# A change to a kernel

A Trainium2 kernel in Tile. Each change is traced through the code before it is run; then its result is given, and at the end why.

## The reference

~~~python
import jax, jax.numpy as jnp
from jax import lax
import numpy as np
D_MODEL = 2048
BATCH = 1
SEQ = 256
DEPTH = 2
GRID_W = 64
HEAD_DIM = 128
NA_HEADS = D_MODEL // HEAD_DIM
NA_WIN_ROWS = 8
NA_WIN_COLS = 16
DIL_GROUPS = ((128, 1), (512, 4), (2048, 16))
DIL_HEADS = 8
ROPE_THETA = 500000.0
ROPE_DIM = HEAD_DIM // 4
D_FF = 4 * D_MODEL
N_MIXERS = 2
BLOCK_Q = 128
EPS = 1e-6
NEG = -1e30
kernel_name = "hybrid_natten_dilated_encoder"
def rms_norm(x, g):
    xf = x.astype(jnp.float32)
    y = xf * lax.rsqrt(jnp.mean(xf * xf, axis=-1, keepdims=True) + EPS)
    return (y * g.astype(jnp.float32)).astype(x.dtype)
def sq_relu_mlp(h, w1, w2):
    return jnp.square(jax.nn.relu(h @ w1)) @ w2
def neighbourhood_attention(h, w_qkv, rpb, w_o):
    B, T, _ = h.shape
    rows = T // GRID_W
    kh = min(NA_WIN_ROWS, rows)
    kw = NA_WIN_COLS
    qkv = (h @ w_qkv).reshape(B, rows, GRID_W, 3, NA_HEADS, HEAD_DIM)
    q = qkv[:, :, :, 0] * (HEAD_DIM ** -0.5)
    k = qkv[:, :, :, 1]
    v = qkv[:, :, :, 2]
    cols = np.arange(GRID_W)
    col_start = np.clip(cols - kw // 2, 0, GRID_W - kw)
    col_mask = (cols[None, :] >= col_start[:, None]) & (cols[None, :] < col_start[:, None] + kw)
    col_idx = np.clip(cols[None, :] - cols[:, None] + NA_WIN_COLS - 1, 0, 2 * NA_WIN_COLS - 2)
    rpb_cols = rpb[:, :, col_idx].transpose(0, 2, 1, 3)
    mask = jnp.asarray(col_mask)[:, None, :]
    def one_row(r):
        rs = jnp.clip(r - kh // 2, 0, rows - kh)
        q_r = lax.dynamic_index_in_dim(q, r, axis=1, keepdims=False)
        k_r = lax.dynamic_slice_in_dim(k, rs, kh, axis=1)
        v_r = lax.dynamic_slice_in_dim(v, rs, kh, axis=1)
        row_off = rs + jnp.arange(kh) - r
        bias = jnp.take(rpb_cols, row_off + NA_WIN_ROWS - 1, axis=2)
        s = jnp.einsum('bqhd,brwhd->bhqrw', q_r, k_r).astype(jnp.float32)
        s = s + bias.astype(jnp.float32)[None]
        s = jnp.where(mask, s, NEG)
        p = jax.nn.softmax(s, axis=(-2, -1))
        return jnp.einsum('bhqrw,brwhd->bqhd', p.astype(v.dtype), v_r)
    out = lax.map(one_row, jnp.arange(rows))
    out = out.transpose(1, 0, 2, 3, 4).reshape(B, T, NA_HEADS * HEAD_DIM)
    return out @ w_o
def apply_partial_rotary(x, cos, sin):
    half = ROPE_DIM // 2
    x1 = x[..., :half]
    x2 = x[..., half:ROPE_DIM]
    return jnp.concatenate([x1 * cos - x2 * sin, x2 * cos + x1 * sin, x[..., ROPE_DIM:]], axis=-1)
def banded_attention(q, k, v, half):
    L, hd = q.shape[-2], q.shape[-1]
    lead = q.shape[:-2]
    nl = len(lead)
    qb = min(BLOCK_Q, L)
    nb = -(-L // qb)
    pad = nb * qb - L
    qp = jnp.pad(q, [(0, 0)] * nl + [(0, pad), (0, 0)]).reshape(*lead, nb, qb, hd)
    kp = jnp.pad(k, [(0, 0)] * nl + [(half, half + pad), (0, 0)])
    vp = jnp.pad(v, [(0, 0)] * nl + [(half, half + pad), (0, 0)])
    idx = np.arange(nb)[:, None] * qb + np.arange(qb + 2 * half)[None, :]
    kb = jnp.take(kp, idx, axis=-2)
    vb = jnp.take(vp, idx, axis=-2)
    qpos = np.arange(nb)[:, None] * qb + np.arange(qb)[None, :]
    kpos = idx - half
    valid = ((np.abs(kpos[:, None, :] - qpos[:, :, None]) <= half)
             & (kpos[:, None, :] >= 0) & (kpos[:, None, :] < L))
    s = jnp.einsum('...nqd,...nkd->...nqk', qp, kb).astype(jnp.float32)
    s = jnp.where(jnp.asarray(valid), s, NEG)
    lse = jax.nn.logsumexp(s, axis=-1)
    p = jnp.exp(s - lse[..., None])
    o = jnp.einsum('...nqk,...nkd->...nqd', p.astype(v.dtype), vb)
    o = o.reshape(*lead, nb * qb, hd)[..., :L, :]
    lse = lse.reshape(*lead, nb * qb)[..., :L]
    return o, lse
def dilated_attention(h, w_qkv, w_o):
    B, T, _ = h.shape
    G = len(DIL_GROUPS)
    qkv = (h @ w_qkv).reshape(B, T, G, 3, DIL_HEADS, HEAD_DIM)
    pos = jnp.arange(T, dtype=jnp.float32)
    inv_freq = ROPE_THETA ** (-jnp.arange(0, ROPE_DIM, 2, dtype=jnp.float32) / ROPE_DIM)
    ang = pos[:, None] * inv_freq[None, :]
    cos = jnp.cos(ang)[:, None, :].astype(h.dtype)
    sin = jnp.sin(ang)[:, None, :].astype(h.dtype)
    outs, lses = [], []
    for g, (window, dil) in enumerate(DIL_GROUPS):
        L = T // dil
        n_side = (window // 2) // dil
        def split(t):
            return t.reshape(B, L, dil, DIL_HEADS, HEAD_DIM).transpose(0, 3, 2, 1, 4)
        q = apply_partial_rotary(qkv[:, :, g, 0], cos, sin) * (HEAD_DIM ** -0.5)
        k = apply_partial_rotary(qkv[:, :, g, 1], cos, sin)
        v = qkv[:, :, g, 2]
        o, lse = banded_attention(split(q), split(k), split(v), n_side)
        outs.append(o.transpose(0, 3, 2, 1, 4).reshape(B, T, DIL_HEADS, HEAD_DIM))
        lses.append(lse.transpose(0, 3, 2, 1).reshape(B, T, DIL_HEADS))
    wts = jax.nn.softmax(jnp.stack(lses, axis=0), axis=0)
    o = jnp.einsum('gbth,gbthd->bthd', wts.astype(h.dtype), jnp.stack(outs, axis=0))
    return o.reshape(B, T, DIL_HEADS * HEAD_DIM) @ w_o
def setup_inputs(seed: int = 0) -> dict:
    key = jax.random.key(seed)
    ks = jax.random.split(key, 16)
    f32 = jnp.float32
    G = len(DIL_GROUPS)
    def w(k, shape, fan_in):
        return jax.random.normal(k, shape, f32) * (fan_in ** -0.5)
    def gain(k):
        return 1.0 + 0.02 * jax.random.normal(k, (D_MODEL,), f32)
    return {
        "x": jax.random.normal(ks[0], (BATCH, SEQ, D_MODEL), f32),
        "na_norm": gain(ks[1]),
        "na_wqkv": w(ks[2], (D_MODEL, 3 * NA_HEADS * HEAD_DIM), D_MODEL),
        "na_rpb": 0.1 * jax.random.normal(ks[3], (NA_HEADS, 2 * NA_WIN_ROWS - 1, 2 * NA_WIN_COLS - 1), f32),
        "na_wo": w(ks[4], (NA_HEADS * HEAD_DIM, D_MODEL), NA_HEADS * HEAD_DIM),
        "ffn0_norm": gain(ks[5]),
        "ffn0_w1": w(ks[6], (D_MODEL, D_FF), D_MODEL),
        "ffn0_w2": w(ks[7], (D_FF, D_MODEL), D_FF),
        "dil_norm": gain(ks[8]),
        "dil_wqkv": w(ks[9], (D_MODEL, G * 3 * DIL_HEADS * HEAD_DIM), D_MODEL),
        "dil_wo": w(ks[10], (DIL_HEADS * HEAD_DIM, D_MODEL), DIL_HEADS * HEAD_DIM),
        "ffn1_norm": gain(ks[11]),
        "ffn1_w1": w(ks[12], (D_MODEL, D_FF), D_MODEL),
        "ffn1_w2": w(ks[13], (D_FF, D_MODEL), D_FF),
        "final_norm": gain(ks[14]),
    }
def reference(x, na_norm, na_wqkv, na_rpb, na_wo, ffn0_norm, ffn0_w1, ffn0_w2,
              dil_norm, dil_wqkv, dil_wo, ffn1_norm, ffn1_w1, ffn1_w2, final_norm):
    mixer_norms = (na_norm, dil_norm)
    ffns = ((ffn0_norm, ffn0_w1, ffn0_w2), (ffn1_norm, ffn1_w1, ffn1_w2))
    for i in range(DEPTH):
        m = i % N_MIXERS
        hn = rms_norm(x, mixer_norms[m])
        if m == 0:
            x = x + neighbourhood_attention(hn, na_wqkv, na_rpb, na_wo)
        else:
            x = x + dilated_attention(hn, dil_wqkv, dil_wo)
        g, w1, w2 = ffns[i]
        x = x + sq_relu_mlp(rms_norm(x, g), w1, w2)
    return rms_norm(x, final_norm)
_drawn_inputs = setup_inputs
def setup_inputs(seed=0):
    import zlib
    import numpy as np
    out = dict(_drawn_inputs(seed))
    spreads = {}
    factors = {'na_norm': 7.214,
     'na_rpb': 2.717,
     'ffn0_norm': 2.935,
     'dil_norm': 8.0,
     'ffn1_norm': 12.824,
     'final_norm': 7.816}
    for name, (base, spread) in spreads.items():
        noise = np.random.default_rng([zlib.crc32(name.encode()), seed]).standard_normal(out[name].shape)
        drawn = base * np.exp(spread * noise) if base else spread * noise
        out[name] = __import__('jax').numpy.asarray(drawn.astype(out[name].dtype))
    for name, factor in factors.items():
        out[name] = (out[name] * factor).astype(out[name].dtype)
    return out
~~~

## The kernel

This version passes the check below. Parts that the changes do not touch are left out, as marked.

~~~python
from contextlib import ExitStack
import concourse.bass as bass
import concourse.tile as tile
from concourse import mybir
from concourse.masks import make_identity
from concourse._compat import with_exitstack
F32 = mybir.dt.float32
F32R = mybir.dt.float32r
AF = mybir.ActivationFunctionType
ALU = mybir.AluOpType
AX = mybir.AxisListType
P = 128
T = 256
D = 2048
KT = D // P
NB = D // 512
HD = 128
DFF = 8192
EPS = 1e-6
SCALE = HD ** -0.5
GRID_W = 64
ROWS = T // GRID_W
RPB = 15 * 31
class Step:
    def __init__(self, src, quarters):
        self.src = src
        self.quarters = quarters
        self.evac = []
        self.tasks = [[] for _ in range(4)]
        self.post = []
@with_exitstack
def tile_encoder(ctx: ExitStack, tc: tile.TileContext, ins, out):
    nc = tc.nc
    const = ctx.enter_context(tc.tile_pool(name="const", bufs=1))
    wpool = ctx.enter_context(tc.tile_pool(name="wpool", bufs=3))
    hlpool = ctx.enter_context(tc.tile_pool(name="hlpool", bufs=4))
    big = ctx.enter_context(tc.tile_pool(name="big", bufs=9))
    mid = ctx.enter_context(tc.tile_pool(name="mid", bufs=9))
    tmp = ctx.enter_context(tc.tile_pool(name="tmp", bufs=2))
    small = ctx.enter_context(tc.tile_pool(name="small", bufs=4))
    ps_acc = ctx.enter_context(tc.tile_pool(name="ps_acc", bufs=3, space=bass.MemoryType.PSUM))
    ps_misc = ctx.enter_context(tc.tile_pool(name="ps_misc", bufs=2, space=bass.MemoryType.PSUM))
    ctx.enter_context(tc.manual_schedule())
    x = const.tile([P, 2, D], F32, name="x")
    ident = const.tile([P, P], F32, name="ident")
    make_identity(nc, ident)
    warm = const.tile([P, 1], F32, name="warm")
    nc.vector.memset(warm, 1.0)
    nc.scalar.copy(warm, warm)
    gT = const.tile([P, 4, KT], F32, name="gT")
    namask = const.tile([P, GRID_W], F32, name="namask")
    rope_c = const.tile([32, T], F32, name="rope_c")
    rope_s = const.tile([32, T], F32, name="rope_s")
    x_in = ins["x"].rearrange("(t p) d -> p t d", p=P)
    steps = []
    def load(i):
        if i >= len(steps):
            return
        s = steps[i]
        s.w = wpool.tile([P, 4, 512], F32, name="w", tag="w")
        s.hi, s.lo = [None] * 2, [None] * 2
        if i:
            nc.sync.dma_start(s.w, s.src)
    def load_half(i, u):
        nc.sync.dma_start(steps[i].w[:, 2 * u:2 * u + 2, :], steps[i].src[:, 2 * u:2 * u + 2, :])
    def prep(i, u):
        if i >= len(steps):
            return
        s = steps[i]
        hi = hlpool.tile([P, 2, 512], F32R, name="wh", tag="wh")
        lo = hlpool.tile([P, 2, 512], F32R, name="wl", tag="wl")
        part = s.w[:, 2 * u:2 * u + 2, :]
        if i:
            split(hi, lo, part)
        else:
            for a in range(2):
                split(hi[:, a], lo[:, a], part[:, a])
        s.hi[u], s.lo[u] = hi, lo
    def block(w, k, c):
        return w[4 * k * P:4 * (k + 1) * P, c:c + 512].rearrange("(a p) n -> p a n", p=P)
    def split(dst_hi, dst_lo, src):
        nc.scalar.copy(dst_hi, src)
        nc.vector.tensor_tensor(out=dst_lo, in0=src, in1=dst_hi.bitcast(F32), op=ALU.subtract)
    def three(o, left, right, start, stop):
        nc.tensor.matmul(o, left[0], right[0], start=start, stop=False)
        nc.tensor.matmul(o, left[0], right[1], start=False, stop=False)
        nc.tensor.matmul(o, left[1], right[0], start=False, stop=stop)
    def gemm_cols(w, col, xT, nk, done):
        acc = {}
        made = []
        for k in range(nk):
            def quarter(s, n, k=k):
                if k == 0:
                    if s is steps[0]:
                        n = (0, 2, 1, 3)[n]
                    if n % 2 == 0:
                        acc[n // 2] = ps_acc.tile([P, 2, 512], F32, name="acc", tag="acc")
                    js, parts = range(n // 2 * 2, n // 2 * 2 + 2), range(n % 2 * 2, n % 2 * 2 + 2)
                else:
                    js, parts = range(4), (n,)
                for j in js:
                    o = acc[j // 2][:, j % 2, :]
                    cs = slice(j * P, (j + 1) * P)
                    for a in parts:
                        xt = xT[k][:, a]
                        first = k == 0 and a == 0
                        last = k == nk - 1 and a == 3
                        nc.tensor.matmul(o, s.hi[a // 2][:, a % 2, cs], xt.rearrange("p h t -> p (h t)"),
                                         start=first, stop=False)
                        nc.tensor.matmul(o[:, :T], s.lo[a // 2][:, a % 2, cs], xt[:, 0, :],
                                         start=False, stop=last)
            s = Step(block(w, k, col), quarter)
            steps.append(s)
            made.append(s)
        for j in range(2):
            def ev(j=j):
                b = tmp.tile([P, 2, T], F32, name="b", tag="b", bufs=2)
                nc.scalar.copy(b, acc[j][:, :, T:])
                z = tmp.tile([P, 2, T], F32, name="z", tag="z", bufs=2)
                nc.vector.tensor_tensor(out=z, in0=acc[j][:, :, :T], in1=b, op=ALU.add)
                acc[("z", j)] = z
            made[-1].evac.append(ev)
        made[-1].post.append(lambda: done([acc[("z", j)] for j in range(2)]))
        return made
    def products(o, s, xt, a, ts_, start, stop):
        xh, xl = xt[:, a, 0, ts_], xt[:, a, 1, ts_]
        wh, wl = s.hi[a // 2][:, a % 2, :], s.lo[a // 2][:, a % 2, :]
        nc.tensor.matmul(o, xh, wh, start=start, stop=False)
        nc.tensor.matmul(o, xh, wl, start=False, stop=False)
        nc.tensor.matmul(o, xl, wh, start=False, stop=stop)
    def gemm_rows(w, col, xT, ks, acc, first_k, last_k, apart=False):
        made = []
        for k in ks:
            def quarter(s, a, k=k):
                if k == first_k and a == 0:
                    tiles = [ps_acc.tile([P, 2, 512], F32, name="acc", tag="acc") for _ in range(1 + apart)]
                    for tb in range(2):
                        acc[tb] = tiles[tb * apart][:, tb, :]
                for tb in range(2):
                    products(acc[tb], s, xT[k], a, slice(tb * P, (tb + 1) * P),
                             k == first_k and a == 0, k == last_k and a == 3)
            s = Step(block(w, k, col), quarter)
            steps.append(s)
            made.append(s)
        return made
    class Norm:
        def __init__(self, n, perm):
            self.n, self.perm = n, perm
            self.xT = [None] * NB
            self.ss = small.tile([P, 2, NB], F32, name="ss", tag="ss", bufs=2)
        def squares(self, c):
            for tb in range(2):
                junk = tmp.tile([P, 512], F32, name="junk", tag="p", bufs=5)
                nc.scalar.activation(junk, x[:, tb, c * 512:(c + 1) * 512], AF.Square,
                                     accum_out=self.ss[:, tb, c:c + 1])
        def transposes(self, c, half):
            self.tp = ps_misc.tile([P, 2, T], F32, name="misc", tag="misc")
            for a in range(2):
                kt = 4 * c + 2 * half + a
                for tb in range(2):
                    nc.tensor.transpose(self.tp[:, a, tb * P:(tb + 1) * P], x[:, tb, kt * P:(kt + 1) * P], ident)
        def parts(self, c, half):
            if half == 0:
                self.xT[c] = big.tile([P, 4, 2, T], F32R, name="xT", tag="big")
            xT = self.xT[c]
            for which, a in [(which, 2 * half + a) for which in ("hi", "lo") for a in range(2)]:
                src = self.tp[:, a % 2, :]
                hi, lo = xT[:, a, 0, :], xT[:, a, 1, :]
                if self.perm:
                    src = src.rearrange("p (j s r) -> p r s j", s=4, r=4)
                    hi = hi.rearrange("p (r s j) -> p r s j", s=4, r=4)
                    lo = lo.rearrange("p (r s j) -> p r s j", s=4, r=4)
                g = gT[:, self.n, 4 * c + a:4 * c + a + 1]
                if which == "hi":
                    nc.scalar.activation(hi, src, AF.Copy, scale=g)
                elif self.perm:
                    gx = tmp.tile([P, T], F32, name="gx", tag="p", bufs=5)
                    nc.vector.tensor_scalar(out=gx.rearrange("p (r s j) -> p r s j", s=4, r=4), in0=src,
                                            scalar1=g, scalar2=None, op0=ALU.mult)
                    nc.vector.tensor_tensor(out=xT[:, a, 1, :], in0=gx, in1=xT[:, a, 0, :].bitcast(F32),
                                            op=ALU.subtract)
                else:
                    nc.vector.scalar_tensor_tensor(out=lo, in0=src, scalar=g, in1=hi.bitcast(F32),
                                                   op0=ALU.mult, op1=ALU.subtract)
        def rstd(self):
            r = rsqrt_mean(self.ss)
            self.r = r
            self.rw = tmp.tile([P, 2, P], F32, name="rw", tag="p", bufs=5)
            nc.vector.tensor_copy(self.rw, r.unsqueeze(2).to_broadcast([P, 2, P]))
        def rows(self):
            self.bc_ps = ps_misc.tile([P, 2, T], F32, name="misc", tag="misc")
            for tb in range(2):
                nc.tensor.matmul(self.bc_ps[:, 0, tb * P:(tb + 1) * P], self.rw[:, tb, :], ident,
                                 start=True, stop=True)
        def rows_out(self):
            self.bc = small.tile([P, T], F32, name="rbc", tag="rbc", bufs=2)
            src, dst = self.bc_ps[:, 0, :], self.bc
            if self.perm:
                src = src.rearrange("p (j s r) -> p r s j", s=4, r=4)
                dst = dst.rearrange("p (r s j) -> p r s j", s=4, r=4)
            nc.vector.tensor_copy(dst, src)
        def cols(self):
            self.r_ps = ps_misc.tile([P, 2, T], F32, name="misc", tag="misc")
            for tb in range(2):
                nc.tensor.matmul(self.r_ps[:, 0, 2 * tb:2 * tb + 2], self.bc[:, tb * P:(tb + 1) * P],
                                 ident[:, 0:2], start=True, stop=True)
        def cols_out(self):
            self.r = small.tile([P, 2], F32, name="rstd", tag="rstd", bufs=2)
            nc.vector.tensor_copy(self.r, self.r_ps[:, 0, 0:4].rearrange("p (t u) -> p t u", u=2)[:, :, 0])
    def rsqrt_mean(ss):
        a = small.tile([P, 2], F32, name="ms", tag="ms", bufs=2)
        nc.vector.tensor_reduce(out=a, in_=ss, op=ALU.add, axis=AX.X)
        nc.vector.tensor_scalar(out=a, in0=a, scalar1=1.0 / D, scalar2=EPS, op0=ALU.mult, op1=ALU.add)
        r = small.tile([P, 2], F32, name="rstd", tag="rstd", bufs=2)
        nc.scalar.sqrt(r, a)
        nc.vector.reciprocal(r, r)
        u = small.tile([P, 2], F32, name="ru", tag="ru", bufs=2)
        nc.vector.tensor_tensor(out=u, in0=r, in1=r, op=ALU.mult)
        nc.vector.tensor_tensor(out=u, in0=u, in1=a, op=ALU.mult)
        nc.vector.tensor_scalar(out=u, in0=u, scalar1=-0.5, scalar2=1.5, op0=ALU.mult, op1=ALU.add)
        nc.vector.tensor_tensor(out=r, in0=r, in1=u, op=ALU.mult)
        return r
    def add_rows(made, col_block, acc, norm, chunk_done):
        cs = slice(col_block * 512, (col_block + 1) * 512)
        if norm is not None and norm() in fin and col_block == NB - 1:
            return
        for tb in range(2):
            made[-1].evac.append(lambda tb=tb: nc.vector.tensor_tensor(
                out=x[:, tb, cs], in0=x[:, tb, cs], in1=acc[tb], op=ALU.add))
        if norm is not None:
            made[-1].post.append(lambda: norm().squares(col_block))
        if chunk_done is not None:
            chunk_done(made[-1], col_block)
    later = []
    late = []
    def run_late():
        if late:
            late.pop(0)()
    fin = []
    def at(i, pe=None, post=None, quarter=1):
        later.append((i, pe, post, quarter))
    def pending_norm(get):
        def chunk_done(step, c):
            i = steps.index(step)
            for half in range(2):
                at(i + 1, lambda half=half: get().transposes(c, half), lambda half=half: get().parts(c, half),
                   quarter=1 + half)
            if c == NB - 1:
                at(i, None, lambda: get().rstd())
                at(i + 2, lambda: get().rows(), lambda: get().rows_out())
                if get().perm:
                    at(i + 3, lambda: get().cols(), lambda: get().cols_out())
        return chunk_done
    norms = [Norm(0, False), None, None, None]
    n0 = norms[0]
    na_oT = [None] * 4
    rpb = ins["rpb"]
    def split_v(acc, r):
        hi = mid.tile([P, 2, 512], F32R, name="v", tag="mid")
        lo = mid.tile([P, 2, 512], F32R, name="v", tag="mid")
        for tb in range(2):
            nc.scalar.activation(hi[:, tb, :], acc[tb], AF.Copy, scale=r[:, tb:tb + 1])
        for tb in range(2):
            nc.vector.scalar_tensor_tensor(out=lo[:, tb, :], in0=acc[tb], scalar=r[:, tb:tb + 1],
                                           in1=hi[:, tb, :].bitcast(F32), op0=ALU.mult, op1=ALU.subtract)
        return hi, lo
    class NaHeads:
        def __init__(self, c):
            self.c = c
        def load_bias(self, h):
            if h == 0:
                self.bias = big.tile([P, 4, 6, GRID_W], F32, name="bias", tag="big")
            for e in range(2):
                nc.sync.dma_start(self.bias[e * GRID_W:(e + 1) * GRID_W, h],
                                  bass.AP(rpb.tensor, (self.c * 4 + h) * RPB + (5 - e) * 31 - 48,
                                          [[1, GRID_W], [31, 6], [1, GRID_W]]))
        def mask_bias(self):
            v = self.bias.rearrange("p h o c -> p (h o) c")
            nc.vector.tensor_tensor(out=v, in0=v, in1=namask.unsqueeze(1).to_broadcast([P, 24, GRID_W]),
                                    op=ALU.add)
        def qk(self, which):
            t = [mid.tile([P, 4, T], F32R, name="qk", tag="mid") for _ in range(2)]
            setattr(self, which, t)
            scale = SCALE if which == "q" else 1.0
            def done(zs):
                for z in zs:
                    nc.vector.scalar_tensor_tensor(
                        out=z, in0=z, scalar=scale, in1=n0.bc.unsqueeze(1).to_broadcast([P, 2, T]),
                        op0=ALU.mult, op1=ALU.mult)
                for j, z in enumerate(zs):
                    split(t[0][:, 2 * j:2 * j + 2, :], t[1][:, 2 * j:2 * j + 2, :], z)
            return done
        def v_out(self, acc):
            self.v = split_v(acc, n0.r)
        def s1_pe(self, h):
            s = ps_misc.tile([P, 2, T], F32, name="misc", tag="misc")
            self.s = s
            for tb in range(2):
                three(s[:, tb, :], [q[:, h, tb * P:(tb + 1) * P] for q in self.q],
                      [k[:, h, :] for k in self.k], True, True)
        def s1_post(self, h):
            p = tmp.tile([P, 2, T], F32, name="p", tag="p", bufs=5)
            for tb in range(2):
                nc.vector.tensor_tensor(out=p[:, tb, :].rearrange("p (r c) -> p r c", c=GRID_W),
                                        in0=self.s[:, tb, :].rearrange("p (r c) -> p r c", c=GRID_W),
                                        in1=self.bias[:, h, 2 - 2 * tb:6 - 2 * tb, ::-1], op=ALU.add)
            softmax(p)
            setattr(self, f"p{h}", p)
        def s2_pe(self, h):
            pt = ps_misc.tile([P, 2, T], F32, name="misc", tag="misc")
            self.pt = pt
            p = getattr(self, f"p{h}")
            for kt in range(2):
                for tb in range(2):
                    nc.tensor.transpose(pt[:, kt, tb * P:(tb + 1) * P], p[:, tb, kt * P:(kt + 1) * P], ident)
        def s2_post(self, h):
            t = [tmp.tile([P, 2, T], F32R, name="pT", tag="p", bufs=5) for _ in range(2)]
            split(t[0], t[1], self.pt)
            setattr(self, f"pT{h}", t)
        def s3_pe(self, h):
            o = ps_misc.tile([P, 2, T], F32, name="misc", tag="misc")
            self.o = o
            pT = getattr(self, f"pT{h}")
            for kt in range(2):
                three(o[:, 0, :], [v[:, kt, h * P:(h + 1) * P] for v in self.v], [t[:, kt, :] for t in pT],
                      kt == 0, kt == 1)
        def s3_post(self, h):
            if na_oT[self.c] is None:
                na_oT[self.c] = big.tile([P, 4, 2, T], F32R, name="oT", tag="big")
            t = na_oT[self.c]
            split(t[:, h, 0, :], t[:, h, 1, :], self.o[:, 0, :])
    def softmax(p):
        m = small.tile([P, 2], F32, name="m", tag="m")
        nc.vector.tensor_reduce(out=m, in_=p, op=ALU.max, axis=AX.X, negate=True)
        z = small.tile([P, 2], F32, name="sum", tag="sum")
        for tb in range(2):
            nc.scalar.activation(p[:, tb, :], p[:, tb, :], AF.Exp, bias=m[:, tb:tb + 1],
                                 accum_out=z[:, tb:tb + 1])
        nc.vector.reciprocal(z, z)
        for tb in range(2):
            nc.vector.tensor_scalar(out=p[:, tb, :], in0=p[:, tb, :], scalar1=z[:, tb:tb + 1], scalar2=None,
                                    op0=ALU.mult)
    wqkv = ins["na_wqkv"]
    NA_TASKS = ("s1", 0), ("s1", 1), ("s2", 0), ("s1", 2), ("s3", 0), ("s2", 1), ("s1", 3), ("s3", 1), \
        ("s2", 2), ("s3", 2), ("s2", 3), ("s3", 3)
    for c in range(4):
        H = NaHeads(c)
# ... lines 348 to 354 left out
        acc = {}
# ... lines 356 to 359 left out
        for n, (task, h) in enumerate(NA_TASKS):
            at(i + 1 + n, lambda H=H, h=h, task=task: getattr(H, task + "_pe")(h),
               lambda H=H, h=h, task=task: getattr(H, task + "_post")(h))
    def rows_apart(pair, xT, acc, finish):
        for tb, s in enumerate(pair):
            def quarter(s, n, tb=tb):
                for a in (n % 2 * 2, n % 2 * 2 + 1):
                    products(acc[tb], pair[n // 2], xT[2 + n // 2], a, slice(tb * P, (tb + 1) * P),
                             False, n == 3 and a == 3)
            s.quarters = quarter
            s.evac.append(lambda tb=tb: finish(tb, acc))
    def out_rows(w, xT, nk, norm, chunk_done, order=None):
        accs = [{} for _ in range(NB)]
        last = norm is not None and norm() in fin
        order = order or [(c, k) for c in range(NB) for k in range(nk)]
        for c, k in order:
            made = gemm_rows(w, c * 512, xT, [k], accs[c], 0, nk - 1, apart=last and c == NB - 1)
            if k == nk - 1:
                add_rows(made, c, accs[c], norm, chunk_done)
        if last:
            rows_apart(steps[-2:], xT, accs[-1], fin[0].finish)
    def begin_norm(n, perm):
        norms[n] = Norm(n, perm)
        return pending_norm(lambda: norms[n])
    out_rows(ins["na_wo"], na_oT, 4, lambda: norms[1], begin_norm(1, False),
             [(c, k) for c in range(3) for k in range(3)] + [(c, 3) for c in range(3)] + [(3, k) for k in range(4)])
    def ffn(norm, w1, w2, next_norm, next_done):
        for g in range(4):
            hT = [None] * 4
            for c in range(4):
                def done(zs, c=c, hT=hT):
                    t = hT[c] = big.tile([P, 4, 2, T], F32R, name="hT", tag="big")
                    for z in zs:
                        nc.vector.scalar_tensor_tensor(
                            out=z, in0=z, scalar=0.0, in1=norm.bc.unsqueeze(1).to_broadcast([P, 2, T]),
                            op0=ALU.max, op1=ALU.mult)
                        nc.scalar.activation(z, z, AF.Square)
                    for j, z in enumerate(zs):
                        split(t[:, 2 * j:2 * j + 2, 0, :], t[:, 2 * j:2 * j + 2, 1, :], z)
                gemm_cols(w1, (4 * g + c) * 512, norm.xT, 4, done)
            w2g = w2[g * D:(g + 1) * D, :]
            last = g == 3
            out_rows(w2g, hT, 4, next_norm if last else None, next_done if last else None)
# ... lines 403 to 406 left out
    def make_rope():
        dm = mid.tile([P, 2, 512], F32, name="dmask", tag="mid")
        nc.scalar.dma_start(dm, ins["dmask"].rearrange("p (t k) -> p t k", t=2))
        rope["mask"] = dm
        for which, scale in (("q", SCALE), ("k", 1.0)):
            a = tmp.tile([P, T], F32, name="ra", tag="ra" + which, bufs=1)
            b = tmp.tile([32, T], F32, name="rb", tag="rb" + which, bufs=1)
            nc.vector.tensor_scalar(out=a, in0=n2.bc, scalar1=scale, scalar2=None, op0=ALU.mult)
            nc.vector.tensor_tensor(out=b, in0=a[:32], in1=rope_s, op=ALU.mult)
            nc.vector.tensor_tensor(out=a[:32], in0=a[:32], in1=rope_c, op=ALU.mult)
            rope[which] = (a, b)
    SWAP = [(i + 16) % 32 for i in range(32)]
    class DilHeads:
        def __init__(self, hh):
            self.hh = hh
            self.q, self.k, self.v, self.sc = {}, {}, {}, {}
        def qk(self, which, g):
            dt = F32R if g == 0 else F32
            t = [mid.tile([P, 4, T], dt, name="qk", tag="mid") for _ in range(2 if g == 0 else 1)]
            getattr(self, which)[g] = t
            a, b = rope[which]
            def turn(j, z):
                o = z if g == 0 else t[0][:, 2 * j:2 * j + 2, :]
                sh = tmp.tile([32, 2, T], F32, name="sh", tag="p", bufs=5)
                nc.vector.stream_shuffle(sh, z[:32], SWAP)
                nc.vector.tensor_tensor(out=sh, in0=sh, in1=b.unsqueeze(1).to_broadcast([32, 2, T]), op=ALU.mult)
                nc.vector.tensor_tensor(out=o, in0=z, in1=a.unsqueeze(1).to_broadcast([P, 2, T]), op=ALU.mult)
                nc.vector.tensor_tensor(out=o[:32], in0=o[:32], in1=sh, op=ALU.add)
            def parts(j, z):
                if g == 0:
                    split(t[0][:, 2 * j:2 * j + 2, :], t[1][:, 2 * j:2 * j + 2, :], z)
            def done(zs):
                late.append(lambda: turn(0, zs[0]))
                late.append(lambda: [turn(1, zs[1]), parts(0, zs[0])])
                late.append(lambda: parts(1, zs[1]))
            return done
        def v_out(self, g, acc):
            if g == 0:
                self.v[g] = split_v(acc, n2.r)
                return
            t = mid.tile([P, 2, 512], F32, name="v", tag="mid")
            self.v[g] = t
            for tb in range(2):
                nc.scalar.activation(t[:, tb, :], acc[tb], AF.Copy, scale=n2.r[:, tb:tb + 1])
        def s1_pe(self, h, g):
            s = ps_misc.tile([P, 2, T], F32, name="misc", tag="misc")
            self.s = s
            n = T if g == 0 else P
            for tb in range(2):
                blk = slice(tb * P, (tb + 1) * P)
                keys = slice(0, T) if g == 0 else blk
                q, k = [t[:, h, blk] for t in self.q[g]], [t[:, h, keys] for t in self.k[g]]
                if g == 0:
                    three(s[:, tb, :], q, k, True, True)
                else:
                    nc.tensor.matmul(s[:, tb, :n], q[0], k[0], start=True, stop=True)
        def s1_post(self, h, g):
            if h % 2 == 0 and g == 0:
                self.sc[h // 2] = big.tile([P, 2, 2, 512], F32, name="sc", tag="big")
            p = self.sc[h // 2][:, h % 2]
            ks = (slice(0, 256), slice(256, 384), slice(384, 512))[g]
            n = T if g == 0 else P
            nc.vector.tensor_tensor(out=p[:, :, ks], in0=self.s[:, :, :n], in1=rope["mask"][:, :, ks], op=ALU.add)
            if g == 2:
                softmax(p)
        def s2_pe(self, h):
            p = self.sc[h // 2][:, h % 2]
            self.pt = [ps_misc.tile([P, 2, T], F32, name="misc", tag="misc") for _ in range(2)]
            for tb in range(2):
                blk = slice(tb * P, (tb + 1) * P)
                for kt in range(2):
                    nc.tensor.transpose(self.pt[0][:, kt, blk], p[:, tb, kt * P:(kt + 1) * P], ident)
                for g in (1, 2):
                    nc.tensor.transpose(self.pt[1][:, g - 1, blk], p[:, tb, (g + 1) * P:(g + 2) * P], ident)
        def s2_post(self, h):
            pT = mid.tile([P, 4, T], F32R, name="dpT", tag="mid")
            hi, lo = pT[:, 0:2, :], pT[:, 2:4, :]
            t = tmp.tile([P, 2, T], F32, name="dpTd", tag="p", bufs=5)
            split(hi, lo, self.pt[0])
            nc.scalar.copy(t, self.pt[1])
            setattr(self, f"pT{h}", (hi, lo, t))
        def s3_pe(self, h):
            o = ps_misc.tile([P, 2, T], F32, name="misc", tag="misc")
            self.o = o
            hi, lo, pT = getattr(self, f"pT{h}")
            hs = slice(h * P, (h + 1) * P)
            for kt in range(2):
                three(o[:, 0, :], [v[:, kt, hs] for v in self.v[0]], [hi[:, kt, :], lo[:, kt, :]], kt == 0, False)
            for g in (1, 2):
                for tb in range(2):
                    blk = slice(tb * P, (tb + 1) * P)
                    nc.tensor.matmul(o[:, 0, blk], self.v[g][:, tb, hs], pT[:, g - 1, blk], start=False,
                                     stop=(g == 2 and tb == 1))
        def s3_post(self, h):
            if dil_oT[self.hh] is None:
                dil_oT[self.hh] = big.tile([P, 4, 2, T], F32R, name="oT", tag="big")
            t = dil_oT[self.hh]
            src = self.o[:, 0, :].rearrange("p (r s j) -> p j s r", r=4, s=4)
            hi = t[:, h, 0, :].rearrange("p (j s r) -> p j s r", r=4, s=4)
            lo = t[:, h, 1, :].rearrange("p (j s r) -> p j s r", r=4, s=4)
            nc.scalar.copy(hi, src)
            nc.vector.tensor_tensor(out=lo, in0=src, in1=hi.bitcast(F32), op=ALU.subtract)
    wd = ins["dil_wqkv"]
    at(len(steps) + 2, None, make_rope)
    for hh in range(2):
        H = DilHeads(hh)
# ... lines 513 to 533 left out
    class Final:
        perm = False
        def __init__(self):
            self.ss = small.tile([P, 2, NB], F32, name="ss", tag="ss", bufs=2)
            self.part = small.tile([P, 2], F32, name="part", tag="part", bufs=1)
            self.o_v = out.rearrange("(t p) d -> p t d", p=P)
        def load(self):
            self.g = big.tile([P, D], F32, name="gf", tag="big")
            nc.scalar.dma_start(self.g, ins["final_norm"].to_broadcast([P, D]))
        def halve(self):
            nc.vector.tensor_scalar(out=self.g, in0=self.g, scalar1=-0.5, scalar2=None, op0=ALU.mult)
        def square(self, c, tb):
            cs = slice(c * 512, (c + 1) * 512)
            junk = tmp.tile([P, 512], F32, name="junk", tag="p", bufs=5)
            nc.scalar.activation(junk, x[:, tb, cs], AF.Square, accum_out=self.ss[:, tb, c:c + 1])
        def times_gain(self, c, tb):
            cs = slice(c * 512, (c + 1) * 512)
            nc.vector.tensor_tensor(out=x[:, tb, cs], in0=x[:, tb, cs], in1=self.g[:, cs], op=ALU.mult)
        def squares(self, c):
            for tb in range(2):
                self.square(c, tb)
                self.times_gain(c, tb)
            if c == NB - 2:
                nc.vector.tensor_reduce(out=self.part, in_=self.ss[:, :, :NB - 1], op=ALU.add, axis=AX.X)
                nc.vector.tensor_scalar(out=self.part, in0=self.part, scalar1=1.0 / D, scalar2=EPS,
                                        op0=ALU.mult, op1=ALU.add)
        def finish(self, tb, acc):
            cs = slice((NB - 1) * 512, D)
            nc.vector.tensor_tensor(out=x[:, tb, cs], in0=x[:, tb, cs], in1=acc[tb], op=ALU.add)
            self.square(NB - 1, tb)
            ms = small.tile([P, 1], F32, name="fms", tag="fms", bufs=2)
            nc.vector.tensor_scalar(out=ms, in0=self.ss[:, tb, NB - 1:], scalar1=1.0 / D,
                                    scalar2=self.part[:, tb:tb + 1], op0=ALU.mult, op1=ALU.add)
            r = small.tile([P, 1], F32, name="fr", tag="fr", bufs=2)
            nc.scalar.sqrt(r, ms)
            nc.vector.reciprocal(r, r)
            u = small.tile([P, 1], F32, name="fu", tag="fu", bufs=2)
            nc.vector.scalar_tensor_tensor(out=u, in0=r, scalar=ms, in1=r, op0=ALU.mult, op1=ALU.mult)
            nc.vector.scalar_tensor_tensor(out=r, in0=u, scalar=-3.0, in1=r, op0=ALU.add, op1=ALU.mult)
            for c in range(NB):
                cs = slice(c * 512, (c + 1) * 512)
                if c == 0:
                    nc.vector.tensor_scalar(out=x[:, tb, cs], in0=x[:, tb, cs], scalar1=r, scalar2=None,
                                            op0=ALU.mult)
                elif c == NB - 1:
                    nc.vector.scalar_tensor_tensor(out=x[:, tb, cs], in0=x[:, tb, cs], scalar=r, in1=self.g[:, cs],
                                                   op0=ALU.mult, op1=ALU.mult)
                else:
                    nc.scalar.activation(x[:, tb, cs], x[:, tb, cs], AF.Copy, scale=r)
                nc.sync.dma_start(self.o_v[:, tb, cs], x[:, tb, cs])
    fin.append(Final())
    at(len(steps) + 100, None, fin[0].load)
    at(len(steps) + 104, None, fin[0].halve)
    ffn(norms[3], ins["ffn1_w1"], ins["ffn1_w2"], lambda: fin[0], None)
    for i, pe, post, q in later:
        if pe is None:
            steps[i].post.append(post)
        else:
            steps[i].tasks[q].append((pe, post))
    def load_x(begin, end):
        nc.sync.dma_start(x[:, :, begin:end], x_in[:, :, begin:end])
    nc.scalar.dma_start(gT, ins["gains"].rearrange("p (n k) -> p n k", k=KT))
    load(0)
    for u in range(2):
        load_x(256 * u, 256 * (u + 1))
        load_half(0, u)
    load_x(512, 1024)
    load(1)
    load_x(1024, 1536)
    load(2)
    load_x(1536, 2048)
    nc.scalar.dma_start(namask, ins["namask"])
    nc.scalar.dma_start(rope_c, ins["rope_c"])
    nc.scalar.dma_start(rope_s, ins["rope_s"])
    for half in range(2):
        n0.transposes(0, half)
        n0.parts(0, half)
        prep(0, half)
    load(3)
    for c in range(1, 4):
        for half in range(2):
            steps[c - 1].tasks[int(c > 1) + half].insert(0, (lambda c=c, half=half: n0.transposes(c, half),
                                                lambda c=c, half=half: n0.parts(c, half)))
    for c in range(NB):
        steps[(0, 1, 1, 2)[c]].post.append(lambda c=c: n0.squares(c))
    steps[2].post.append(n0.rstd)
    steps[3].tasks[3].append((n0.rows, n0.rows_out))
    for i, s in enumerate(steps):
        if i == 1:
            load(4)
        for n in range(4):
            s.quarters(s, n)
            for pe, post in s.tasks[n]:
                pe()
            if n == 1 and i > 2:
                prep(i + 2, 0)
            for pe, post in s.tasks[n]:
                post()
            if n == 1:
                run_late()
            if i == 0 and n in (1, 2):
                prep(1, n - 1)
            if i in (1, 2) and n == 2:
                prep(i + 2, 0)
        for f in s.evac:
            f()
        if i == 0:
            prep(2, 0)
        prep(i + 2, 1)
        load(i + 5)
        for f in s.post:
            f()
        run_late()
        if i < len(steps) - 2:
            s.w = s.hi = s.lo = None
_WEIGHTS = ["na_wqkv", "na_wo", "ffn0_w1", "ffn0_w2", "dil_wqkv", "dil_wo", "ffn1_w1", "ffn1_w2"]
def _constants():
    import numpy as np
    c = np.arange(GRID_W)
    start = np.clip(c - 8, 0, GRID_W - 16)
    ok = (c[None, :] >= start[:, None]) & (c[None, :] < start[:, None] + 16)
    na = np.where(ok, 0.0, -1e30).astype(np.float32)[:, ::-1]
    na = np.ascontiguousarray(np.concatenate([na, na], axis=0))
    i = np.arange(T)
    tok = (i // 64) + 4 * ((i // 16) % 4) + 16 * (i % 16)
    dm = np.full((T, 512), -1e30, np.float32)
    dm[:, :256][np.abs(tok[:, None] - tok[None, :]) <= 64] = 0.0
    for tb in range(2):
        q = tok[tb * P:(tb + 1) * P]
        for n, dil in ((0, 4), (1, 16)):
            same = (q[:, None] % dil) == (q[None, :] % dil)
            dm[tb * P:(tb + 1) * P, 256 + n * P:256 + (n + 1) * P][same] = 0.0
    dm = np.ascontiguousarray(dm.reshape(2, P, 512).transpose(1, 0, 2).reshape(P, 1024))
    inv = np.float32(500000.0) ** (-np.arange(0, 32, 2, dtype=np.float32) / np.float32(32))
    ang = tok.astype(np.float32)[None, :] * inv.astype(np.float32)[:, None]
    cos, sin = np.cos(ang).astype(np.float32), np.sin(ang).astype(np.float32)
    return {
        "namask": na,
        "dmask": dm,
        "rope_c": np.ascontiguousarray(np.concatenate([cos, cos], axis=0)),
        "rope_s": np.ascontiguousarray(np.concatenate([-sin, sin], axis=0)),
    }
def kernel(**inputs):
    import numpy as np
    import concourse.bacc as bacc
    from concourse.bass_utils import run_bass_kernel_spmd
    data = {name: np.ascontiguousarray(inputs[name]) for name in _WEIGHTS}
    data["x"] = np.ascontiguousarray(inputs["x"]).reshape(T, D)
    gains = [np.asarray(inputs[n]).reshape(KT, P).T for n in ("na_norm", "ffn0_norm", "dil_norm", "ffn1_norm")]
    data["gains"] = np.ascontiguousarray(np.concatenate(gains, axis=1))
    data["final_norm"] = np.ascontiguousarray(inputs["final_norm"]).reshape(1, D)
    data["rpb"] = np.ascontiguousarray(np.asarray(inputs["na_rpb"])[:, :, ::-1]).reshape(16, RPB)
    data.update(_constants())
    nc = bacc.Bacc("TRN2", target_bir_lowering=False, num_devices=1)
    ins = {
        name: nc.dram_tensor(f"in_{name}_dram", a.shape, mybir.dt.from_np(a.dtype), kind="ExternalInput").ap()
        for name, a in data.items()
    }
    out = nc.dram_tensor("out_0_dram", (T, D), F32, kind="ExternalOutput").ap()
    with tile.TileContext(nc) as tc:
        tile_encoder(tc, ins, out)
    r = run_bass_kernel_spmd(nc, [{f"in_{name}_dram": a for name, a in data.items()}], core_ids=[0])
    return r.results[0]["out_0_dram"].reshape(1, T, D)
~~~

## The check

Each version is built for the chip and then run in the instruction-level simulator with its race detector on. The run must end, and the outputs must be finite and agree with the reference within bounds. A version can fail by a data race, a semaphore race, a deadlock, NaN or inf, wrong values, a read of memory that it has not written, or a refusal by the build. The simulator fills memory that was never written with NaN and refuses most reads of bytes that still belong to an earlier tile. Tile gives a tile its slot at its first write; tiles of one tag take their slots in the order in which the code first writes them, while other ready work may be reordered; a deadlock over slots is found when the kernel is built.

## Change 1, to the kernel above

~~~diff
--- before.py
+++ after.py
@@ -44,9 +44,8 @@
     x = const.tile([P, 2, D], F32, name="x")
     ident = const.tile([P, P], F32, name="ident")
     make_identity(nc, ident)
-    warm = const.tile([P, 1], F32, name="warm")
+    warm = tmp.tile([P, 512], mybir.dt.bfloat16, name="warm", tag="p", bufs=5)
     nc.vector.memset(warm, 1.0)
-    nc.scalar.copy(warm, warm)
     gT = const.tile([P, 4, KT], F32, name="gT")
     namask = const.tile([P, GRID_W], F32, name="namask")
     rope_c = const.tile([32, T], F32, name="rope_c")
@@ -61,21 +60,17 @@
         s.hi, s.lo = [None] * 2, [None] * 2
         if i:
             nc.sync.dma_start(s.w, s.src)
-    def load_half(i, u):
-        nc.sync.dma_start(steps[i].w[:, 2 * u:2 * u + 2, :], steps[i].src[:, 2 * u:2 * u + 2, :])
+    def load_part(i, rows):
+        nc.sync.dma_start(steps[i].w[:, rows], steps[i].src[:, rows])
     def prep(i, u):
         if i >= len(steps):
             return
         s = steps[i]
         hi = hlpool.tile([P, 2, 512], F32R, name="wh", tag="wh")
         lo = hlpool.tile([P, 2, 512], F32R, name="wl", tag="wl")
-        part = s.w[:, 2 * u:2 * u + 2, :]
+        s.hi[u], s.lo[u] = hi, lo
         if i:
-            split(hi, lo, part)
-        else:
-            for a in range(2):
-                split(hi[:, a], lo[:, a], part[:, a])
-        s.hi[u], s.lo[u] = hi, lo
+            split(hi, lo, s.w[:, 2 * u:2 * u + 2, :])
     def block(w, k, c):
         return w[4 * k * P:4 * (k + 1) * P, c:c + 512].rearrange("(a p) n -> p a n", p=P)
     def split(dst_hi, dst_lo, src):
@@ -90,14 +85,13 @@
         made = []
         for k in range(nk):
             def quarter(s, n, k=k):
+                js, parts = range(4), (n,)
                 if k == 0:
-                    if s is steps[0]:
-                        n = (0, 2, 1, 3)[n]
-                    if n % 2 == 0:
-                        acc[n // 2] = ps_acc.tile([P, 2, 512], F32, name="acc", tag="acc")
-                    js, parts = range(n // 2 * 2, n // 2 * 2 + 2), range(n % 2 * 2, n % 2 * 2 + 2)
-                else:
-                    js, parts = range(4), (n,)
+                    if s is not steps[0]:
+                        js, parts = range(n // 2 * 2, n // 2 * 2 + 2), range(n % 2 * 2, n % 2 * 2 + 2)
+                    for j in js:
+                        if j % 2 == 0 and parts[0] == 0:
+                            acc[j // 2] = ps_acc.tile([P, 2, 512], F32, name="acc", tag="acc")
                 for j in js:
                     o = acc[j // 2][:, j % 2, :]
                     cs = slice(j * P, (j + 1) * P)
@@ -212,14 +206,52 @@
         nc.vector.tensor_reduce(out=a, in_=ss, op=ALU.add, axis=AX.X)
         nc.vector.tensor_scalar(out=a, in0=a, scalar1=1.0 / D, scalar2=EPS, op0=ALU.mult, op1=ALU.add)
         r = small.tile([P, 2], F32, name="rstd", tag="rstd", bufs=2)
+        rsqrt(r, a, small.tile([P, 2], F32, name="ru", tag="ru", bufs=2))
+        return r
+    def rsqrt(r, a, u):
         nc.scalar.sqrt(r, a)
         nc.vector.reciprocal(r, r)
-        u = small.tile([P, 2], F32, name="ru", tag="ru", bufs=2)
         nc.vector.tensor_tensor(out=u, in0=r, in1=r, op=ALU.mult)
         nc.vector.tensor_tensor(out=u, in0=u, in1=a, op=ALU.mult)
         nc.vector.tensor_scalar(out=u, in0=u, scalar1=-0.5, scalar2=1.5, op0=ALU.mult, op1=ALU.add)
         nc.vector.tensor_tensor(out=r, in0=r, in1=u, op=ALU.mult)
-        return r
+    class FirstNorm(Norm):
+        def __init__(self):
+            self.n, self.perm = 0, False
+            self.xT, self.src = [None] * NB, [None] * NB
+        def load(self, c, rows=slice(0, 4)):
+            if self.src[c] is None:
+                self.src[c] = mid.tile([P, 4, T], F32, name="xs", tag="mid")
+            nc.sync.dma_start(self.src[c][:, rows],
+                              ins["xT"].rearrange("p (c a t) -> p c a t", c=NB, a=4)[:, c, rows])
+        def part(self, c, a):
+            if a == 0:
+                self.xT[c] = big.tile([P, 4, 2, T], F32R, name="xT", tag="big")
+            hi, lo = self.xT[c][:, a, 0, :], self.xT[c][:, a, 1, :]
+            g = gT[:, 0, 4 * c + a:4 * c + a + 1]
+            nc.scalar.activation(hi, self.src[c][:, a], AF.Copy, scale=g)
+            nc.vector.scalar_tensor_tensor(out=lo, in0=self.src[c][:, a], scalar=g, in1=hi.bitcast(F32),
+                                           op0=ALU.mult, op1=ALU.subtract)
+        def squares(self, c):
+            sq = mid.tile([P, 4, T], F32, name="sq", tag="mid")
+            nc.scalar.square(sq, self.src[c])
+            if c:
+                nc.vector.tensor_tensor(out=self.sum, in0=self.sum, in1=sq, op=ALU.add)
+            else:
+                self.sum = sq
+        def ones(self):
+            self.one = tmp.tile([P, P], F32, name="ones", tag="p", bufs=5)
+            nc.vector.memset(self.one, 1.0)
+        def rows(self):
+            self.ss_ps = ps_misc.tile([P, 2, T], F32, name="misc", tag="misc")
+            for a in range(4):
+                nc.tensor.matmul(self.ss_ps[:, 0, :], self.one, self.sum[:, a], start=(a == 0), stop=(a == 3))
+        def rows_out(self):
+            self.bc = small.tile([P, T], F32, name="rbc", tag="rbc", bufs=2)
+            ms = tmp.tile([P, T], F32, name="ms", tag="p", bufs=5)
+            nc.vector.tensor_scalar(out=ms, in0=self.ss_ps[:, 0, :], scalar1=1.0 / D, scalar2=EPS,
+                                    op0=ALU.mult, op1=ALU.add)
+            rsqrt(self.bc, ms, tmp.tile([P, T], F32, name="ru", tag="p", bufs=5))
     def add_rows(made, col_block, acc, norm, chunk_done):
         cs = slice(col_block * 512, (col_block + 1) * 512)
         if norm is not None and norm() in fin and col_block == NB - 1:
@@ -251,7 +283,7 @@
                 if get().perm:
                     at(i + 3, lambda: get().cols(), lambda: get().cols_out())
         return chunk_done
-    norms = [Norm(0, False), None, None, None]
+    norms = [FirstNorm(), None, None, None]
     n0 = norms[0]
     na_oT = [None] * 4
     rpb = ins["rpb"]
@@ -585,39 +617,46 @@
     at(len(steps) + 100, None, fin[0].load)
     at(len(steps) + 104, None, fin[0].halve)
     ffn(norms[3], ins["ffn1_w1"], ins["ffn1_w2"], lambda: fin[0], None)
+    def load_x(c):
+        nc.sync.dma_start(x[:, :, c * 512:(c + 1) * 512], x_in[:, :, c * 512:(c + 1) * 512])
+    for c in range(NB):
+        at(6 + c, None, lambda c=c: load_x(c))
+        if c:
+            at(c - 1, lambda: None, lambda c=c: [n0.part(c, a) for a in range(4)], quarter=0)
+        at(max(c - 1, 0), None, lambda c=c: n0.squares(c))
+    at(2, None, n0.ones)
+    at(3, n0.rows, n0.rows_out, quarter=3)
+    at(5, n0.cols, n0.cols_out)
     for i, pe, post, q in later:
         if pe is None:
             steps[i].post.append(post)
         else:
             steps[i].tasks[q].append((pe, post))
-    def load_x(begin, end):
-        nc.sync.dma_start(x[:, :, begin:end], x_in[:, :, begin:end])
     nc.scalar.dma_start(gT, ins["gains"].rearrange("p (n k) -> p n k", k=KT))
+    nc.scalar.copy(warm[:, :1], warm[:, :1])
     load(0)
-    for u in range(2):
-        load_x(256 * u, 256 * (u + 1))
-        load_half(0, u)
-    load_x(512, 1024)
-    load(1)
-    load_x(1024, 1536)
-    load(2)
-    load_x(1536, 2048)
+    n0.load(0, slice(0, 1))
+    load_part(0, slice(0, 1))
+    n0.load(0, slice(1, 4))
+    load_part(0, slice(1, 2))
+    load_part(0, slice(2, 4))
+    for c in range(1, NB):
+        n0.load(c)
+        if c < 3:
+            load(c)
     nc.scalar.dma_start(namask, ins["namask"])
     nc.scalar.dma_start(rope_c, ins["rope_c"])
     nc.scalar.dma_start(rope_s, ins["rope_s"])
-    for half in range(2):
-        n0.transposes(0, half)
-        n0.parts(0, half)
-        prep(0, half)
+    idle = ps_misc.tile([P, 2, T], F32, name="misc", tag="misc")
+    for _ in range(8):
+        nc.tensor.matmul(idle.rearrange("p a t -> p (a t)"), warm[:, :P], warm, start=True, stop=True)
+    prep(0, 0)
+    prep(0, 1)
+    s = steps[0]
+    for a in range(4):
+        n0.part(0, a)
+        split(s.hi[a // 2][:, a % 2], s.lo[a // 2][:, a % 2], s.w[:, a])
     load(3)
-    for c in range(1, 4):
-        for half in range(2):
-            steps[c - 1].tasks[int(c > 1) + half].insert(0, (lambda c=c, half=half: n0.transposes(c, half),
-                                                lambda c=c, half=half: n0.parts(c, half)))
-    for c in range(NB):
-        steps[(0, 1, 1, 2)[c]].post.append(lambda c=c: n0.squares(c))
-    steps[2].post.append(n0.rstd)
-    steps[3].tasks[3].append((n0.rows, n0.rows_out))
     for i, s in enumerate(steps):
         if i == 1:
             load(4)
@@ -625,16 +664,14 @@
             s.quarters(s, n)
             for pe, post in s.tasks[n]:
                 pe()
-            if n == 1 and i > 2:
+            if i == 0 and n in (1, 2):
+                prep(1, n - 1)
+            elif n == 1:
                 prep(i + 2, 0)
             for pe, post in s.tasks[n]:
                 post()
             if n == 1:
                 run_late()
-            if i == 0 and n in (1, 2):
-                prep(1, n - 1)
-            if i in (1, 2) and n == 2:
-                prep(i + 2, 0)
         for f in s.evac:
             f()
         if i == 0:
@@ -679,6 +716,7 @@
     from concourse.bass_utils import run_bass_kernel_spmd
     data = {name: np.ascontiguousarray(inputs[name]) for name in _WEIGHTS}
     data["x"] = np.ascontiguousarray(inputs["x"]).reshape(T, D)
+    data["xT"] = np.ascontiguousarray(data["x"].T.reshape(KT, P, T).transpose(1, 0, 2)).reshape(P, KT * T)
     gains = [np.asarray(inputs[n]).reshape(KT, P).T for n in ("na_norm", "ffn0_norm", "dil_norm", "ffn1_norm")]
     data["gains"] = np.ascontiguousarray(np.concatenate(gains, axis=1))
     data["final_norm"] = np.ascontiguousarray(inputs["final_norm"]).reshape(1, D)
~~~

### Trace

1. Hunks in order.
 - `warm` becomes `[P, 512]` bf16 in `tmp`, tag `p` (5 slots). Its ScalarE copy moves later and covers `[:, :1]`.
 - `load_half` becomes `load_part`. `prep` sets `s.hi`/`s.lo` first and does not write for step 0.
 - `gemm_cols.quarter`: step 0 takes all four `j` with one part per quarter. Allocation of `acc` moves inside the loop.
 - `rsqrt(r, a, u)` is factored out.
 - New `FirstNorm`: `xs` and `sq` in `mid`; `ones`, `ms`, `ru` in tag `p`; `ss_ps` in `misc`.
 - Tasks: `load_x` at steps 6..9, `part` in quarter 0, `squares`, `ones`, `rows` at 3, `cols` at 5.
 - Prologue: new load order, eight warm-up matmuls, step 0 splits interleaved with `part`.
 - Main loop: `prep(i + 2, 0)` is at n == 1 for steps 1 and 2 too, ahead of the posts.
 - Host: new input `xT`.

2. Warm tile. VectorE memset fills all 512 bf16 columns; ScalarE copies column 0 in place; the PE reads `warm[:, :P]` and `warm`. Every byte read has a writer. The product is bf16 by bf16, K=128, M=128, N=512, and `idle.rearrange("p a t -> p (a t)")` is 512 fp32, one bank. All eight have `start=True`, and the Trainium skill (PSUM page) has matmuls complete in program order, so rewriting is ordered. `idle` is never read; its slot only awaits the matmuls. Tag `p` slots are already 2 KiB from `[P, 2, T]` F32 and warm needs 1 KiB, so no growth.

3. Step 0 weights. `prep(0, 0)` and `prep(0, 1)` create two wh and two wl tiles. The loop a=0..3 calls `split(s.hi[a // 2][:, a % 2], ...)`: a=0 → hi[0][:,0], a=1 → hi[0][:,1], a=2 → hi[1][:,0], a=3 → hi[1][:,1]. All halves are written before any quarter is emitted. `load_part` covers rows 0, 1, 2..3, so all of w is loaded; `load(0)` only creates the tile.

4. Accumulators. Step 0, n=0: `js=range(4)`, `parts=(0,)`; acc[0] at j=0 and acc[1] at j=2. At n=1..3, `parts[0]` is not 0, so no new tile. For step 4 (k == 0 again): n=0 has j 0,1 with parts 0,1 → acc[0]; n=1 has parts 2,3 → none; n=2 has j 2,3 with parts 0,1 → acc[1]; n=3 none. Does `first` clear a neighbour's bits? Each `acc[j // 2][:, j % 2, :]` is 2 KiB, its own bank, and a=0 comes first for each j. The second matmul has `start=False` into columns already set. Closed.

5. Slots of `w` (3). Order of first writes: 0, 1, 2, then `load(3)` after w0's last split. End of step 0: `load(5)`, after `prep(1, 0)` and `prep(1, 1)` at n=1,2. Start of step 1: `load(4)`, needing w2, read by `prep(2, 0)`/`prep(2, 1)` at the end of step 0. End of step 1: `load(6)` after `prep(3, 1)` takes w3's slot. No load needs a reader queued behind it.

6. Slots of `wh`/`wl` (4). Steps 0 and 1 fill four. Step 2's two follow all of step 0's quarters. At i=1, n=1, `prep(3, 0)` needs hi1[0]; step 1 has k=1, so parts 0 and 1 were emitted at n=0,1. Satisfied; i=2 is alike. At i=4, k == 0 and hi4[0] is still read at n=2, after `prep(6, 0)` is emitted. Could that circle? ACT/DVE wait for PE quarter 2; PE quarter 2 needs a third-plus-one acc slot, freed by step 3's `ev`, which precedes `prep(6, 0)` on ACT and DVE. PE quarter 2 precedes any quarter-2 task. No cycle; the posts of n=1 are behind prep, but quarter 2 does not read them.

7. `xT` host layout. `x.T` reshaped (KT, P, T), transposed to (P, KT, T): element [p, kt, t] = x[t, kt*128+p]. The view `(c a t)` with c=4, a=4 gives t=256 and kt = 4c+a, the same index as the gain `gT[:, 0, 4 * c + a:...]`. For block k of the weights, row (4k+a)*128+p matches. c=0 loads row 0 then rows 1..3; c=1..3 load whole. All bytes are written.

8. When is xT[c] ready? xT[0] is written in the prologue. `at(c - 1, ..., quarter=0)` puts part(1) in step 0, part(2) in step 1, part(3) in step 2, each before step c's quarters. `part` allocates at a == 0. Operands: ScalarE SBUF read with a `[P,1]` scale, VectorE two SBUF inputs both starting at partition 0. Legal, and quadrants agree.

9. `mid` (9 slots). xs 0..3 take four. `squares(0)` and `squares(1)` are at step 0's post, appended in c order, so `self.sum = sq` exists before the add. Then squares(2) at step 1, squares(3) at step 2. Even without releases that is 4 xs + 4 sq = 8; the two q tiles first appear in step 3's post, after xs and sq1..3 have had their last readers emitted and `sum` too. The qk `tile()` calls occur earlier, but slots go by first write. Each tile is 4 KiB, as `[P, 4, T]` already was.

10. Statistics. `ones` is written in step 2's post. Step 3, n=3: four F32 matmuls, `start=(a == 0)`, output [128, 256]; every row is the sum over p and a of the four-chunk sum, i.e. the sum of 2048 squares of ungained x. `ms` = sum/D + EPS, then sqrt, reciprocal and the Newton step into `self.bc`. This is broadcast over partitions as `rows_out` formerly gave, perm False. Tag `p` live set: ones, ms, ru, three of five. Ordering: q's `done` reads `n0.bc` in step 3's post, after quarter 3's post. Closed.

11. `n0.r`. `cols` at step 5 gives out[t, u] = bc[u, t] for u=0,1; `cols_out` picks column 0 of each pair. Original `r` was per token too: same value. The reader is `v_out`; the lines placing the v product (356 to 359) are left out. Step 3's post is the first use of bc; q and k take `gemm_cols` of four steps each. If v followed q directly, its last step would be 7, still after 5. Were v first, steps 0-3, then `gemm_rows` would be step 0, which contradicts the step-0 special case in `gemm_cols`.

12. x itself. `load_x(c)` at steps 6..9 writes all 2048 columns. Removed readers are the n0 transposes and squares. The next readers are `add_rows` of `na_wo`, after the four head groups of qkv products. Written well before, and RAW is tracked on x. No earlier write is overwritten.

13. Names. `rsqrt` is defined before any call executes. `s` and `c` at function level end as they did (`c` = 3). `a` is newly bound there, but methods have their own. `nc.scalar.square` is a method not called elsewhere in the printed code; the Trainium skill says Square is an activation function, not whether this shorthand exists. It matches `nc.scalar.sqrt` in form, so it is a residual build risk.

14. Weighing. No access found lacks a writer, and no slot wait closes a circle. The riskiest access is the q scaling's read of `n0.bc`, produced only in step 3's last quarter; `at(3, n0.rows, n0.rows_out, quarter=3)` places it ahead of the post. Next is the early `prep` at steps 1 and 2, closed by `parts = (n,)` for k > 0. The forecast is a pass, with the `square` shorthand and the never-read `idle` tile as the remaining doubt.

Verdict before the run: it passes the check (chance of passing: 88 in 100).

### Result

The version passed the check.

## Why change 1 passed

A near version gave wrong values:

~~~text
output 0 (1, 256, 2048): relative error 4.530e-01 (under 2e-2 is asked for); farthest at (0, 235, 972): -0.9047918319702148 for 21.69831657409668
~~~

From that version to this one (the hunks that bear on the fault; 4 others are left out):

~~~diff
--- before.py
+++ after.py
@@ -620,6 +623,6 @@
         at(6 + c, None, lambda c=c: load_x(c))
         if c:
-            at(c - 1, None, lambda c=c: [n0.part(c, a) for a in range(4)])
-        at(c, None, lambda c=c: n0.squares(c))
+            at(c - 1, lambda: None, lambda c=c: [n0.part(c, a) for a in range(4)], quarter=0)
+        at(max(c - 1, 0), None, lambda c=c: n0.squares(c))
     at(2, None, n0.ones)
     at(3, n0.rows, n0.rows_out, quarter=3)
~~~

The fragile place is the completeness of the row sum. `rows` multiplies `self.sum` in `at(3, n0.rows, n0.rows_out, quarter=3)`, and step 3's `post` list runs only after quarter 3. `at(max(c - 1, 0), None, lambda c=c: n0.squares(c))` puts chunks 0 and 1 in step 0's post, chunk 2 in step 1's and chunk 3 in step 2's, so all four are added first.

The near version has `at(c, None, lambda c=c: n0.squares(c))`. Chunk 3 is then added in step 3's post, after the four matmuls were issued. They read initialised data holding chunks 0 to 2. Tile orders accesses as the code issues them, so there is no race and no NaN, only a stale value. `ms` is then about 3/4 of its value and `n0.bc` about 1.155 times too large. q, k and, through `cols`, v all inherit it, and the q·k part of the logits, to which the bias is added unscaled, grows by about 4/3 before the softmax. That fits the finite "relative error 4.530e-01". The message names no instruction. The other printed difference only moves `part` from the post of step c - 1 to its quarter 0, which changes no value; four further hunks are not printed. The deciding rule, program order defines what is read, comes from the code and Tile's dependency tracking.

The trace in hindsight. The forecast was right. Steps 9 and 10 decide it: step 9 places squares(3) "at step 2", and step 10 places `rows` at step 3, n=3. Step 10 calls the input a "four-chunk sum" but does not state the comparison with `squares(3)`, and step 14 names the read of `n0.bc` as riskiest instead of the read of `self.sum` that feeds it. Step 11 rested on left-out lines for the place of the v product. Step 13's doubt about `nc.scalar.square` is settled by the pass, as is step 14's about the unread `idle` tile, for the build and simulator only; a chip is not run.

To carry over. When a statistic is accumulated in deferred tasks, list for each chunk the step and phase of its addition and compare the last one with the phase of the first read. A task in a quarter of step i runs before every `post` of step i.
